# A change to a kernel

A Trainium2 kernel in Tile. Each change is traced through the code before it is run; then its result is given, and at the end why.

## The inputs

From the reference program:

~~~python
D_MODEL = 1024
BATCH = 1
SEQ = 256
DEPTH = 2
RET_HEADS = 4
RET_QK_DIM = 128
RET_V_DIM = 256
RET_CHUNK = 128
SB_HEADS = 8
SB_HEAD_DIM = 128
SB_BLOCK = 128
D_FF = 4 * D_MODEL
ROPE_BASE = 10000.0
NORM_EPS = 1e-6
GN_EPS = 1e-5
RET_QK = RET_HEADS * RET_QK_DIM
RET_V = RET_HEADS * RET_V_DIM
SB_W = SB_HEADS * SB_HEAD_DIM
IN_SIZES = (RET_QK, RET_QK, RET_V, RET_V, SB_W, SB_W, SB_W, D_MODEL, D_MODEL)
D_IN = RET_QK * 2 + RET_V * 2 + SB_W * 3 + D_MODEL * 2
kernel_name = 'hybrid_retention_stickbreaking_gated'
_drawn_inputs = setup_inputs
def setup_inputs(seed: int = 0) -> dict:
    key = jax.random.key(seed)
    ks = jax.random.split(key, 10)
    f32 = jnp.float32
    x = jax.random.normal(ks[0], (BATCH, SEQ, D_MODEL), f32)
    w_in = jax.random.normal(ks[1], (DEPTH, D_MODEL, D_IN), f32) * D_MODEL ** -0.5
    p_ret = jax.random.normal(ks[2], (DEPTH, RET_V, D_MODEL), f32) * RET_V ** -0.5
    p_sb = jax.random.normal(ks[3], (DEPTH, SB_W, D_MODEL), f32) * SB_W ** -0.5
    w_out = jax.random.normal(ks[4], (DEPTH, D_MODEL, D_MODEL), f32) * D_MODEL ** -0.5
    w_up = jax.random.normal(ks[5], (DEPTH, D_MODEL, D_FF), f32) * D_MODEL ** -0.5
    w_down = jax.random.normal(ks[6], (DEPTH, D_FF, D_MODEL), f32) * D_FF ** -0.5
    g_mix = 1.0 + 0.02 * jax.random.normal(ks[7], (DEPTH, D_MODEL), f32)
    g_mlp = 1.0 + 0.02 * jax.random.normal(ks[8], (DEPTH, D_MODEL), f32)
    g_final = 1.0 + 0.02 * jax.random.normal(ks[9], (D_MODEL,), f32)
    return {'x': x, 'w_in': w_in, 'p_ret': p_ret, 'p_sb': p_sb, 'w_out': w_out,
            'w_up': w_up, 'w_down': w_down, 'g_mix': g_mix, 'g_mlp': g_mlp,
            'g_final': g_final}
def setup_inputs(seed=0):
    import zlib
    import numpy as np
    out = dict(_drawn_inputs(seed))
    spreads = {}
    factors = {'g_mix': 2.77, 'g_final': 8.088, 'g_mlp': 2.85}
    for name, (base, spread) in spreads.items():
        noise = np.random.default_rng([zlib.crc32(name.encode()), seed]).standard_normal(out[name].shape)
        drawn = base * np.exp(spread * noise) if base else spread * noise
        out[name] = __import__('jax').numpy.asarray(drawn.astype(out[name].dtype))
    for name, factor in factors.items():
        out[name] = (out[name] * factor).astype(out[name].dtype)
    return out
~~~

## The kernel

This version passes the check below. Lines that stand in the diff are not repeated here, as marked.

~~~python
import math
from contextlib import ExitStack
import numpy as np
import concourse.bass as bass
import concourse.tile as tile
from concourse import mybir
from concourse._compat import with_exitstack
F32 = mybir.dt.float32
F32R = mybir.dt.float32r
BF16 = mybir.dt.bfloat16
AF = mybir.ActivationFunctionType
ALU = mybir.AluOpType
PSUM = bass.MemoryType.PSUM
P = 128
D = 1024
S = 256
DEPTH = 2
KT = D // P
RH = 4
SH = 8
D_FF = 4 * D
NORM_EPS = 1e-6
GN_EPS = 1e-5
NEG = -1e30
OFF = {}
_o = 0
for _n, _w in (("q_r", 512), ("k_r", 512), ("v_r", 1024), ("g_r", 1024), ("q_s", 1024),
               ("k_s", 1024), ("v_s", 1024), ("g_a", 1024), ("g_b", 1024)):
    OFF[_n] = _o
    _o += _w
LOOKAHEAD = 3
WARM = 9
RAW_AHEAD = 2
class WeightStream:
    def __init__(self, nc, pools, units):
        self.nc = nc
        self.raw_pool, self.hi_pool, self.lo_pool = pools
        self.units = units
        self.raw = []
        self.parts = {}
        self.split = 0
        self.pos = 0
    def load(self, pieces=1, between=lambda j: None):
        u = len(self.raw)
        t = self.raw_pool.tile([P, 4, 512], F32, tag="raw", name=f"raw{u}")
        src = self.units[u].rearrange("(k p) n -> p k n", p=P)
        n = 4 // pieces
        for j in range(pieces):
            self.nc.sync.dma_start(out=t[:, j * n:(j + 1) * n, :], in_=src[:, j * n:(j + 1) * n, :])
            between(j)
        self.raw.append(t)
    def _split(self, h):
        src = self.raw[h // 2][:, 2 * (h % 2):2 * (h % 2) + 2, :]
        hi = self.hi_pool.tile([P, 2, 512], F32R, tag="hi", name=f"whi{h}")
        lo = self.lo_pool.tile([P, 2, 512], F32R, tag="lo", name=f"wlo{h}")
        for sl in ((slice(0, 1), slice(1, 2)) if h < 2 else (slice(0, 2),)):
            self.nc.scalar.copy(out=hi[:, sl], in_=src[:, sl])
            self.nc.vector.tensor_tensor(out=lo[:, sl], in0=src[:, sl], in1=hi[:, sl].bitcast(F32),
                                         op=ALU.subtract)
        self.parts[h] = (hi, lo)
    def ahead(self, h):
        while self.split < min(h + 1 + LOOKAHEAD, 2 * len(self.units)):
            while len(self.raw) < min(self.split // 2 + 1 + RAW_AHEAD, len(self.units)):
                self.load()
            self._split(self.split)
            self.split += 1
    def take(self):
        h = self.pos
        self.ahead(h)
        self.pos += 1
        return self.parts.pop(h)
@with_exitstack
def kernel_body(ctx, tc, x, w_in, p_ret, p_sb, w_out, w_up, w_down, g_mix, g_mlp, g_final,
                      c_sq, c_tab, c_decay, out):
    nc = tc.nc
    const = ctx.enter_context(tc.tile_pool(name="const", bufs=1))
    big = ctx.enter_context(tc.tile_pool(name="big", bufs=1))
    raw_pool = ctx.enter_context(tc.tile_pool(name="raw", bufs=3))
    hi_pool = ctx.enter_context(tc.tile_pool(name="hi", bufs=4))
    lo_pool = ctx.enter_context(tc.tile_pool(name="lo", bufs=4))
    wk = ctx.enter_context(tc.tile_pool(name="wk", bufs=2))
    small = ctx.enter_context(tc.tile_pool(name="small", bufs=2))
    psA = ctx.enter_context(tc.tile_pool(name="psA", bufs=4, space=PSUM))
    psB = ctx.enter_context(tc.tile_pool(name="psB", bufs=4, space=PSUM))
    units = []
    def add(w, r0, c0):
        units.append(w[r0:r0 + 512, c0:c0 + 512])
    def add_cols(w, c0, n):
        for c in range(c0, c0 + n, 512):
            add(w, 0, c)
            add(w, 512, c)
    for l in range(DEPTH):
        for n, wd in (("q_s", 1024), ("k_s", 1024), ("v_s", 1024), ("q_r", 512), ("k_r", 512),
                      ("v_r", 1024), ("g_r", 1024), ("g_a", 1024), ("g_b", 1024)):
            add_cols(w_in[l], OFF[n], wd)
        for c in (0, 512):
            for w in (p_sb[l], p_ret[l]):
                add(w, 0, c)
                add(w, 512, c)
        add_cols(w_out[l], 0, D)
        for g in range(4):
            add_cols(w_up[l], g * 1024, 1024)
# ... lines 103 to 109 stand in the diff
    ws = WeightStream(nc, (raw_pool, hi_pool, lo_pool), units)
    tc.keep_in_program_order(nc.scalar.preload_act_table_set("natural_log_exp_and_others"))
    nc.scalar.dma_start(out=gn[0:16, :], in_=g_mix.rearrange("l (k p) -> (l k) p", p=P))
    nc.scalar.dma_start(out=gn[16:32, :], in_=g_mlp.rearrange("l (k p) -> (l k) p", p=P))
# ... lines 114 to 120 stand in the diff
    ws.load(2)
    ws.load()
    cst = const.tile([P, 2, P], F32, name="cst")
    nc.sync.dma_start(out=cst, in_=c_sq[:, 1:3, :])
    tri_f, ones = cst[:, 0, :], cst[:, 1, :]
    tab = const.tile([P, 2, S], F32, name="tab")
    nc.sync.dma_start(out=tab, in_=c_tab)
    dec = const.tile([P, RH + 1, S], F32, name="dec")
    nc.sync.dma_start(out=dec, in_=c_decay)
    warm = wk.tile([P, 512], F32, tag="t2", name="warm").bitcast(BF16)[:, 0:512]
    nc.vector.memset(warm, 0.0)
    wps = psA.tile([P, 512], F32, tag="a", name="wps")
    for _ in range(WARM):
        nc.tensor.matmul(wps, lhsT=warm[:, 0:P], rhs=warm, start=True, stop=True)
    gps = psA.tile([P, 512], F32, tag="a", name="gps")
# ... lines 136 to 152 stand in the diff
        r = small.tile([P, 8], F32, tag="r", name="r")
        nc.gpsimd.tensor_tensor(out=r[:, :n], in0=v[:, :n], in1=half[:, :n], op=ALU.pow)
        return r
    def rstd_rows(r):
        dg = wk.tile([P, 2, S], F32, tag="t1", name="dg")[:, 0, :]
        for t in range(2):
            nc.vector.tensor_scalar(dg[:, t * P:(t + 1) * P], ident, r[:, t:t + 1], None, ALU.mult)
        bc = psB.tile([P, 512], F32, tag="b", name="bc")
        nc.tensor.matmul(bc[:, :S], lhsT=ones, rhs=dg, start=True, stop=True)
# ... lines 162 to 191 stand in the diff
                st = first and kk == 0 and o % 2 == 0
                sp = last and kk == 1
                nc.tensor.matmul(dst, lhsT=whi[:, kk, cols], rhs=ahi, start=st, stop=False,
                                 skip_group_check=True)
                nc.tensor.matmul(dst, lhsT=whi[:, kk, cols], rhs=alo, start=False, stop=False,
                                 skip_group_check=True)
                nc.tensor.matmul(dst, lhsT=wlo[:, kk, cols], rhs=ahi, start=False, stop=sp,
# ... lines 199 to 223 stand in the diff
        t2 = wk.tile([P, 2, S], F32, tag="t2", name="t2")
        nc.vector.tensor_tensor(out=t1, in0=src, in1=cr[:, None, :].to_broadcast([P, 2, S]), op=ALU.mult)
        for a, b in ((0, 64), (64, 0)):
# ... lines 227 to 245 stand in the diff
    trir = const.tile([P, P], F32R, name="trir")
# ... lines 247 to 270 stand in the diff
                rcs = small.tile([P, 2], F32, tag="rcs", name="rcs")
                nc.vector.tensor_scalar(rcs, rc[:, 0:2], P ** -0.5, None, ALU.mult)
                cr = wk.tile([P, S], F32, tag="cr", name="cr", bufs=1)
                sr = wk.tile([P, S], F32, tag="sr", name="sr", bufs=1)
                nc.vector.tensor_tensor(out=cr, in0=tab[:, 0, :], in1=rb, op=ALU.mult)
                nc.vector.tensor_tensor(out=sr, in0=tab[:, 1, :], in1=rb, op=ALU.mult)
# ... lines 277 to 295 stand in the diff
            nc.vector.scalar_tensor_tensor(out=lo, in0=src, scalar=rc[:, t:t + 1], in1=hi.bitcast(F32),
                                           op0=ALU.mult, op1=ALU.subtract)
        banks0 = cols512(half_T, h, norm_tick)
        state["evac"] = lambda: evac_q(0, banks0)
        evac_q(1, cols512(half_T, h, norm_tick))
        rc, rb, rcs = state["rc"], state["rb"], state["rcs"]
# ... lines 302 to 335 stand in the diff
                nc.vector.scalar_tensor_tensor(out=two(dst, w), in0=two(src, w), scalar=rcs[:, t:t + 1],
                                               in1=neg[:, None, 0:w].to_broadcast([P, 2, w]), op0=ALU.mult,
                                               op1=ALU.add)
            e = wk.tile([P, 768], F32, tag="e", name="e")
            nc.scalar.activation(e, z, AF.Abs)
            nc.scalar.activation(e, e, AF.Exp, scale=-1.0)
            nc.scalar.activation(e, e, AF.Ln, bias=1.0)
            nc.vector.scalar_tensor_tensor(out=e, in0=z, scalar=0.0, in1=e, op0=ALU.max, op1=ALU.add)
            sk[i] = (z, parts(e, 768))
        def st1(i):
            z, lp = sk[i]
# ... lines 347 to 379 stand in the diff
                    hd, rem = divmod(i - lag, step)
                    if rem == 0 and 0 <= hd < n:
                        fn(hd)
                yield
        def ticker(gen):
            def tick():
                try:
                    next(gen)
                except StopIteration:
                    pass
            return tick
        tc.keep_in_program_order(nc.scalar.preload_act_table_set("natural_log_exp_and_others"))
# ... lines 392 to 398 stand in the diff
            for i, b in enumerate(banks):
                hd = slice(o + 2 * i, o + 2 * i + 2)
# ... lines 401 to 409 stand in the diff
                nc.scalar.activation(gr[:, t, c * 512:(c + 1) * 512], banks[t], AF.Identity,
                                     scale=rc[:, t:t + 1])
        for _ in sg:
            pass
        for c in range(2):
# ... lines 415 to 421 stand in the diff
            nc.tensor.matmul(sp[:, 0:S], lhsT=qk[:, RH + hd, 0:P], rhs=qk[:, hd, :], start=True, stop=False,
                             skip_group_check=True)
            nc.tensor.matmul(sp[:, S:384], lhsT=qk[:, RH + hd, P:S], rhs=qk[:, hd, P:S], start=False, stop=True,
                             skip_group_check=True)
            sc = wk.tile([P, 768], F32, tag="e", name="sc")[:, 0:384]
            for a, b in ((0, 256), (256, 384)):
                nc.vector.tensor_tensor(out=sc[:, a:b], in0=sp[:, a:b], in1=dec[:, hd, 0:b - a], op=ALU.mult)
            rt[hd] = parts(sc, 384)
        def rt1(hd):
# ... lines 431 to 443 stand in the diff
                nc.vector.bn_stats(out=st[:, t, :], in_=op[:, t * S:(t + 1) * S])
                nc.vector.bn_aggr(out=mv[:, t, :], in_=st[:, t, :])
            r = rstd_col(mv[:, :, 1], 2, GN_EPS, 1.0)
            y = wk.tile([P, 2, S], F32, tag="t2", name="y")
            for t in range(2):
                nc.vector.tensor_scalar(y[:, t, :], op[:, t * S:(t + 1) * S], mv[:, t, 0:1], r[:, t:t + 1],
                                        ALU.subtract, ALU.mult)
            nc.vector.tensor_tensor(out=y, in0=y, in1=gr[:, :, e], op=ALU.mult)
# ... lines 452 to 523 stand in the diff
                bk = banks[t] if c == 0 else psA.tile([P, 512], F32, tag="a", name="bk")
                for k in range(KT):
# ... lines 526 to 536 stand in the diff
                i = 2 + t + c // 256
                nc.scalar.activation(s[:, 0:wd], blk[:, cc], AF.Square, accum_out=ms[:, i:i + 1])
                v = small.tile([P, 1], F32, tag="fv", name="fv")
                nc.vector.tensor_scalar(v, ms[:, i:i + 1], 1.0 / D, ms[:, t:t + 1] if c == 0 else prev,
                                        ALU.mult, ALU.add)
                prev = v
                nc.vector.tensor_tensor(out=xg[t][:, 512 + c:512 + c + wd], in0=blk[:, cc],
# ... lines 544 to 575 stand in the diff
                    nc.vector.scalar_tensor_tensor(
# ... lines 577 to 627 stand in the diff
    sq[:, 0, :] = np.eye(P)
    sq[:, 1, :] = i[:, None] >= i[None, :]
    sq[:, 2, :] = 1.0
    pos = np.arange(S, dtype=np.float32)
    half = P // 2
    inv = (np.float32(10000.0) ** (-np.arange(half, dtype=np.float32) / np.float32(half))).astype(np.float32)
    ang = (pos[None, :] * inv[:, None]).astype(np.float32).astype(np.float64)
    tab = np.zeros((P, 2, S), np.float32)
    tab[:, 0, :] = np.concatenate([np.cos(ang), np.cos(ang)], 0)
    tab[:, 1, :] = np.concatenate([np.sin(ang), -np.sin(ang)], 0)
    dec = np.zeros((P, RH + 1, S), np.float32)
    df = np.arange(S)[None, :] - i[:, None]
    for h in range(RH):
        lg = math.log1p(-2.0 ** (-5 - h))
        dec[:, h, :] = np.where(df >= 0, np.exp(lg * np.maximum(df, 0)) * P ** -0.5, 0.0)
    dec[:, RH, :] = np.where(df > 0, 0.0, NEG)
    return {"sq": sq, "tab": tab, "decay": dec}
_INS = ['x', 'w_in', 'p_ret', 'p_sb', 'w_out', 'w_up', 'w_down', 'g_mix', 'g_mlp', 'g_final']
_OUTS = [((1, 256, 1024), 'float32')]
def kernel(**inputs):
    import concourse.bacc as _bacc
    from concourse.bass_utils import run_bass_kernel_spmd as _run
    nc = _bacc.Bacc("TRN2", target_bir_lowering=False, num_devices=1)
    arrays, args = {}, []
    named = [(n, np.ascontiguousarray(inputs[n])) for n in _INS] + list(_constants().items())
    for name, a in named:
        arrays[f"in_{name}_dram"] = a
        args.append(nc.dram_tensor(f"in_{name}_dram", a.shape, mybir.dt.from_np(a.dtype), kind="ExternalInput").ap())
    for i, (shape, dtype) in enumerate(_OUTS):
        dt = mybir.dt.from_np(np.dtype(dtype))
        args.append(nc.dram_tensor(f"out_{i}_dram", shape, dt, kind="ExternalOutput").ap())
    with tile.TileContext(nc) as tc:
        kernel_body(tc, *args)
    r = _run(nc, [arrays], core_ids=[0])
    return r.results[0]["out_0_dram"]
~~~

## The check

Each version is built for the chip and then run in the instruction-level simulator with its race detector on. The run must end, and the outputs must be finite and agree with the reference within bounds. A version can fail by a data race, a semaphore race, a deadlock, NaN or inf, wrong values, a read of memory that it has not written, or a refusal by the build. The simulator fills memory that was never written with NaN and refuses most reads of bytes that still belong to an earlier tile. Tile gives a tile its slot at its first write; tiles of one tag take their slots in the order in which the code first writes them, while other ready work may be reordered; a deadlock over slots is found when the kernel is built.

## Change 1, to the kernel above

~~~diff
--- before.py
+++ after.py
@@ -103,7 +103,7 @@
             for c in (0, 512):
                 add(w_down[l], g * 1024, c)
                 add(w_down[l], g * 1024 + 512, c)
-    xn = big.tile([P, 2, D], F32, tag="g_r", name="xn")
+    xs = big.tile([P, 2, D], F32, tag="x", name="x")
     xv = x[0].rearrange("(t p) d -> p t d", p=P)
     ident = const.tile([P, P], F32, name="ident")
     gn = const.tile([32, P], F32, name="gn")
@@ -114,7 +114,7 @@
     nc.scalar.dma_start(out=ident, in_=c_sq[:, 0, :])
     def load_x(j):
         c = slice(j * 256, (j + 1) * 256)
-        nc.sync.dma_start(out=xn[:, :, c], in_=xv[:, :, c])
+        nc.sync.dma_start(out=xs[:, :, c], in_=xv[:, :, c])
     load_x(0)
     ws.load(4, lambda j: load_x(j // 2 + 1) if j % 2 == 0 else None)
     load_x(3)
@@ -136,17 +136,26 @@
     nc.tensor.transpose(gps[:, :32], gn, ident[0:32, 0:32])
     gcol = const.tile([P, 32], F32, name="gcol")
     nc.vector.tensor_copy(out=gcol, in_=gps[:, :32])
-    xT = big.tile([P, KT, S], F32, tag="xT", name="xT")
     def split_to(hi, lo, src):
         nc.scalar.copy(out=hi, in_=src)
         nc.vector.tensor_tensor(out=lo, in0=src, in1=hi.bitcast(F32), op=ALU.subtract)
-    def gain_split(hi, lo, k, gi, src=None):
+    def part(a, k, j):
+        return a[k // 2][:, k % 2, j, :]
+    def split_pair(a, k, src):
+        split_to(a[k // 2][:, :, 0, :], a[k // 2][:, :, 1, :], src.rearrange("p (a b) -> p a b", a=2))
+    def gain_split(h, k, gi, src):
         g = gcol[:, gi * 8 + k:gi * 8 + k + 1]
-        src = xT[:, k, :] if src is None else src
-        nc.scalar.activation(hi[:, k, :], src, AF.Identity, scale=g)
-        nc.vector.scalar_tensor_tensor(out=lo[:, k, :], in0=src, scalar=g,
-                                       in1=hi[:, k, :].bitcast(F32), op0=ALU.mult,
+        hi, lo = part(h, k, 0), part(h, k, 1)
+        nc.scalar.activation(hi, src, AF.Identity, scale=g)
+        nc.vector.scalar_tensor_tensor(out=lo, in0=src, scalar=g, in1=hi.bitcast(F32), op0=ALU.mult,
                                        op1=ALU.subtract)
+    def turned(src, f0):
+        tp = psB.tile([P, 512], F32, tag="b", name="tp")
+        for a in range(2):
+            for t in range(2):
+                f = f0 + a * P
+                nc.tensor.transpose(tp[:, a * S + t * P:a * S + (t + 1) * P], src(t)[:, f:f + P], ident)
+        return tp
     def rstd_col(ms, n, eps, scale):
         v = small.tile([P, 8], F32, tag="v", name="v")
         nc.vector.tensor_scalar(v[:, :n], ms, scale, eps, ALU.mult, ALU.add)
@@ -162,30 +171,33 @@
         rb = wk.tile([P, S], F32, tag="rb", name="rb", bufs=1)
         nc.vector.tensor_copy(out=rb, in_=bc[:, :S])
         return rb
-    def square_sum(acc, j):
-        s = wk.tile([P, 512], F32, tag="t2", name="sqs")
-        src = xT[:, 2 * j:2 * j + 2, :].rearrange("p a b -> p (a b)")
-        if j == 0:
-            nc.scalar.activation(acc, src, AF.Square)
-        else:
-            nc.scalar.activation(s, src, AF.Square)
-            nc.vector.tensor_tensor(out=acc, in0=acc, in1=s, op=ALU.add)
-    def col_sums(acc):
-        cs = psB.tile([P, 512], F32, tag="b", name="cs")
-        nc.vector.tensor_tensor(out=acc[:, 0:S], in0=acc[:, 0:S], in1=acc[:, S:512], op=ALU.add)
-        for t in range(2):
-            nc.tensor.matmul(cs[:, 2 * t:2 * t + 2], lhsT=acc[:, t * P:(t + 1) * P], rhs=ones[:, 0:2],
-                             start=(t == 0), stop=(t == 1), skip_group_check=True)
-        return rstd_col(cs[:, 0:4:2], 2, NORM_EPS, 1.0 / D)
-    def at(a, k):
-        return a[k // 2][:, k % 2, :] if isinstance(a, list) else a[:, k, :]
+    class Norm:
+        def __init__(self, gi):
+            self.gi = gi
+            self.ms = small.tile([P, 4], F32, tag="ms4", name="ms4")
+            self.h = paired("h", "h")
+        def squares(self, c):
+            for t in range(2):
+                scr = wk.tile([P, 512], F32, tag="t2", name="scr")
+                nc.scalar.activation(scr, xs[:, t, c * 512:(c + 1) * 512], AF.Square,
+                                     accum_out=self.ms[:, 2 * c + t:2 * c + t + 1])
+        def turn(self, j):
+            tp = turned(lambda t: xs[:, t, :], 2 * j * P)
+            for a in range(2):
+                gain_split(self.h, 2 * j + a, self.gi, tp[:, a * S:(a + 1) * S])
+        def turn_half(self, c):
+            self.turn(2 * c)
+            self.turn(2 * c + 1)
+        def rstd(self):
+            ms0 = small.tile([P, 2], F32, tag="ms0", name="ms0")
+            nc.vector.tensor_tensor(out=ms0, in0=self.ms[:, 0:2], in1=self.ms[:, 2:4], op=ALU.add)
+            return rstd_col(ms0, 2, NORM_EPS, 1.0 / D)
     def flat(a):
         return a.rearrange("p a b -> p (a b)")
-    PASSES = ((0, 0), (0, 1), (1, 0))
     def half_T(banks, k0, act, first, last):
         whi, wlo = ws.take()
         for kk in range(2):
-            ahi, alo = (at(a, k0 + kk) for a in act)
+            ahi, alo = (part(act, k0 + kk, j) for j in range(2))
             for o in range(4):
                 dst = banks[o // 2][:, (o % 2) * S:(o % 2 + 1) * S]
                 cols = slice(o * P, (o + 1) * P)
@@ -199,25 +211,26 @@
                                  skip_group_check=True)
     def half_N(banks, k0, act, first, last):
         whi, wlo = ws.take()
-        ahi, alo = act
-        for kk in range(2):
-            k = k0 + kk
-            for t in range(2):
-                tok = slice(t * P, (t + 1) * P)
-                st = first and kk == 0
-                sp = last and kk == 1
-                nc.tensor.matmul(banks[t], lhsT=ahi[:, k, tok], rhs=whi[:, kk, :], start=st, stop=False)
-                nc.tensor.matmul(banks[t], lhsT=alo[:, k, tok], rhs=whi[:, kk, :], start=False, stop=False)
-                nc.tensor.matmul(banks[t], lhsT=ahi[:, k, tok], rhs=wlo[:, kk, :], start=False, stop=sp)
+        for kk, t in sorted(((kk, t) for kk in range(2) for t in range(2)), key=lambda x: x[last]):
+            ahi, alo = (part(act, k0 + kk, j)[:, t * P:(t + 1) * P] for j in range(2))
+            st = first and kk == 0
+            sp = last and kk == 1
+            nc.tensor.matmul(banks[t], lhsT=ahi, rhs=whi[:, kk, :], start=st, stop=False)
+            nc.tensor.matmul(banks[t], lhsT=alo, rhs=whi[:, kk, :], start=False, stop=False)
+            nc.tensor.matmul(banks[t], lhsT=ahi, rhs=wlo[:, kk, :], start=False, stop=sp)
+    PASSES = ((0, 0), (0, 1), (1, 0))
     def two_banks():
         return [psA.tile([P, 512], F32, tag="a", name="pa") for _ in range(2)]
-    def cols512(fn, act, tick):
+    def cols512(fn, act, tick=None):
         banks = two_banks()
         for i in range(4):
             fn(banks, 2 * i, act, i == 0, i == 3)
+            if later:
+                later.pop(0)()
             if tick is not None:
                 tick()
         return banks
+    later = []
     def rot2(dst, bank, cr, sr):
         src = bank.rearrange("p (h t) -> p h t", h=2)
         t1 = wk.tile([P, 2, S], F32, tag="t1", name="t1")
@@ -227,19 +240,11 @@
             nc.vector.tensor_tensor(out=t2[b:b + 64], in0=src[a:a + 64],
                                     in1=sr[a:a + 64, None, :].to_broadcast([64, 2, S]), op=ALU.mult)
         nc.vector.tensor_tensor(out=dst, in0=t1, in1=t2, op=ALU.add)
-    def hT_tiles():
-        return [big.tile([P, KT, S], F32R, tag=t, name=t) for t in ("hhi", "hlo")]
-    h0 = hT_tiles()
-    tps = []
+    def paired(tag, name):
+        return [big.tile([P, 2, 2, S], F32R, tag=f"{tag}{i}", name=name) for i in range(4)]
+    norm0 = Norm(0)
     for j in range(4):
-        tp = psB.tile([P, 512], F32, tag="b", name="tp")
-        tps.append(tp)
-        for a in range(2):
-            for t in range(2):
-                k = 2 * j + a
-                nc.tensor.transpose(tp[:, a * S + t * P:a * S + (t + 1) * P], xn[:, t, k * P:(k + 1) * P], ident)
-        for a in range(2):
-            gain_split(*h0, 2 * j + a, 0, tp[:, a * S:(a + 1) * S])
+        norm0.turn(j)
         ws.ahead(j - LOOKAHEAD)
     half = const.tile([P, 8], F32, name="half")
     nc.vector.memset(half, -0.5)
@@ -247,24 +252,16 @@
     nc.vector.tensor_copy(out=trir, in_=tri_f)
     onesr = const.tile([P, P], F32R, name="onesr")
     nc.vector.tensor_copy(out=onesr, in_=ones)
-    def first_sums():
-        ms4 = small.tile([P, 4], F32, tag="ms4", name="ms4")
-        ms0 = small.tile([P, 2], F32, tag="ms0", name="ms0")
-        for t in range(2):
-            for c in range(2):
-                scr = wk.tile([P, 512], F32, tag="t2", name="scr")
-                nc.scalar.activation(scr, xn[:, t, c * 512:(c + 1) * 512], AF.Square,
-                                     accum_out=ms4[:, 2 * c + t:2 * c + t + 1])
-        nc.vector.tensor_tensor(out=ms0, in0=ms4[:, 0:2], in1=ms4[:, 2:4], op=ALU.add)
-        for j in range(4):
-            nc.vector.tensor_copy(out=xT[:, 2 * j:2 * j + 2, :].rearrange("p a b -> p (a b)"), in_=tps[j])
-        return rstd_col(ms0, 2, NORM_EPS, 1.0 / D)
-    def mix(l, h, rc_fn):
+    def mix(l, norm):
+        h = norm.h
         state = {"n": 0}
         def norm_tick():
             state["n"] += 1
             if state["n"] == 3:
-                state["rc"] = rc_fn()
+                if l == 0:
+                    norm.squares(0)
+                    norm.squares(1)
+                state["rc"] = norm.rstd()
             if state["n"] == 5:
                 rc = state["rc"]
                 rb = rstd_rows(rc)
@@ -277,19 +274,19 @@
                 state.update(rb=rb, rcs=rcs, cr=cr, sr=sr)
             if state["n"] == 6:
                 state["evac"]()
-        qs = [[big.tile([P, 2, S], F32R, tag=f"q{i}{j}", name="qs") for i in range(4)] for j in range(2)]
+        qs = paired("q", "qs")
         q1 = big.tile([P, SH, P], F32, tag="q1", name="q1")
-        k0 = big.tile([P, 2, SH, P], F32R, tag="k0", name="k0")
-        k1 = big.tile([P, SH, P], F32, tag="k1", name="k1")
-        v0 = big.tile([P, 2, D], F32R, tag="v0", name="v0")
-        v1 = big.tile([P, D], F32, tag="v1", name="v1")
+        k0 = [big.tile([P, 2, 4, P], F32R, tag=f"k{c}", name="k0") for c in range(2)]
+        k1 = [big.tile([P, 4, P], F32, tag=f"k{2 + c}", name="k1") for c in range(2)]
+        v0 = [big.tile([P, 2, 512], F32R, tag=f"v{c}", name="v0") for c in range(2)]
+        v1 = [big.tile([P, 512], F32, tag=f"v{2 + c}", name="v1") for c in range(2)]
         def evac_q(c, banks):
             for i, b in enumerate(banks):
                 hd = 4 * c + 2 * i
                 u = wk.tile([P, 2, S], F32, tag="t1", name="u")
                 nc.vector.tensor_tensor(out=u, in0=b.rearrange("p (h t) -> p h t", h=2),
                                         in1=state["rb"][:, None, :].to_broadcast([P, 2, S]), op=ALU.mult)
-                split_to(qs[0][2 * c + i], qs[1][2 * c + i], u)
+                split_pair(qs, hd, flat(u))
                 nc.scalar.copy(out=q1[:, hd:hd + 2, :], in_=u[:, :, P:S])
         def put_v(hi, lo, src, t):
             nc.scalar.activation(hi, src, AF.Identity, scale=rc[:, t:t + 1])
@@ -302,34 +299,34 @@
         for c in range(2):
             banks = cols512(half_T, h, None)
             for i, b in enumerate(banks):
-                hd = slice(4 * c + 2 * i, 4 * c + 2 * i + 2)
+                hd = slice(2 * i, 2 * i + 2)
                 bv = b.rearrange("p (h t) -> p h t", h=2)
-                split_to(k0[:, 0, hd, :], k0[:, 1, hd, :], bv[:, :, 0:P])
-                nc.scalar.copy(out=k1[:, hd, :], in_=bv[:, :, P:S])
+                split_to(k0[c][:, 0, hd, :], k0[c][:, 1, hd, :], bv[:, :, 0:P])
+                nc.scalar.copy(out=k1[c][:, hd, :], in_=bv[:, :, P:S])
         for c in range(2):
             banks = cols512(half_N, h, None)
-            cols = slice(c * 512, (c + 1) * 512)
-            put_v(v0[:, 0, cols], v0[:, 1, cols], banks[0], 0)
-            nc.scalar.activation(v1[:, cols], banks[1], AF.Identity, scale=rc[:, 1:2])
+            put_v(v0[c][:, 0, :], v0[c][:, 1, :], banks[0], 0)
+            nc.scalar.activation(v1[c], banks[1], AF.Identity, scale=rc[:, 1:2])
         neg = dec[:, RH, :]
         sk = {}
-        sb = [[None] * 4, [None] * 4]
+        sb = [None] * 4
         def parts(src, n):
-            hi = wk.tile([P, 768], F32R, tag="phi", name="phi", bufs=1)[:, 0:n]
-            lo = wk.tile([P, 768], F32R, tag="plo", name="plo", bufs=1)[:, 0:n]
-            split_to(hi, lo, src)
-            return hi, lo
+            a = wk.tile([P, 2, 768], F32R, tag="parts", name="parts", bufs=1)[:, :, 0:n]
+            split_to(a[:, 0, :], a[:, 1, :], src)
+            return a
         def two(a, w):
             return a.rearrange("p (h t) -> p h t", t=w)
         def st0(i):
             z0 = psB.tile([P, 512], F32, tag="b", name="z0")
             z1 = psB.tile([P, 512], F32, tag="b", name="z1")
+            c, r = divmod(2 * i, 4)
             for j in range(2):
                 for n, (a, b) in enumerate(PASSES):
-                    nc.tensor.matmul(z0[:, j * S:(j + 1) * S], lhsT=k0[:, a, 2 * i + j, :], rhs=qs[b][i][:, j, :],
-                                     start=(n == 0 and j == 0), stop=(n == 2 and j == 1), skip_group_check=True)
+                    nc.tensor.matmul(z0[:, j * S:(j + 1) * S], lhsT=k0[c][:, a, r + j, :],
+                                     rhs=part(qs, 2 * i + j, b), start=(n == 0 and j == 0),
+                                     stop=(n == 2 and j == 1), skip_group_check=True)
             for j in range(2):
-                nc.tensor.matmul(z1[:, j * P:(j + 1) * P], lhsT=k1[:, 2 * i + j, :], rhs=q1[:, 2 * i + j, :],
+                nc.tensor.matmul(z1[:, j * P:(j + 1) * P], lhsT=k1[c][:, r + j, :], rhs=q1[:, 2 * i + j, :],
                                  start=(j == 0), stop=(j == 1), skip_group_check=True)
             z = wk.tile([P, 768], F32, tag="z", name="z")
             for dst, src, w, t in ((z[:, 0:512], z0, S, 0), (z[:, 512:768], z1[:, 0:S], P, 1)):
@@ -347,33 +344,32 @@
             c0 = psB.tile([P, 512], F32, tag="b", name="c0")
             c1 = psB.tile([P, 512], F32, tag="b", name="c1")
             for n in range(2):
-                nc.tensor.matmul(c0, lhsT=trir, rhs=lp[n][:, 0:512], start=(n == 0), stop=False,
+                nc.tensor.matmul(c0, lhsT=trir, rhs=lp[:, n, 0:512], start=(n == 0), stop=False,
                                  skip_group_check=True)
-                nc.tensor.matmul(c1[:, 0:S], lhsT=trir, rhs=lp[n][:, 512:768], start=(n == 0), stop=(n == 1))
-                nc.tensor.matmul(two(c0, S)[:, :, P:S], lhsT=onesr, rhs=two(lp[n][:, 512:768], P), start=False,
+                nc.tensor.matmul(c1[:, 0:S], lhsT=trir, rhs=lp[:, n, 512:768], start=(n == 0), stop=(n == 1))
+                nc.tensor.matmul(two(c0, S)[:, :, P:S], lhsT=onesr, rhs=two(lp[:, n, 512:768], P), start=False,
                                  stop=(n == 1), skip_group_check=True)
             w = wk.tile([P, 768], F32, tag="e", name="w")
             nc.vector.tensor_tensor(out=w[:, 0:512], in0=z[:, 0:512], in1=c0, op=ALU.subtract)
             nc.vector.tensor_tensor(out=w[:, 512:768], in0=z[:, 512:768], in1=c1[:, 0:S], op=ALU.subtract)
             nc.scalar.activation(w, w, AF.Exp)
-            whi = wk.tile([P, 512], F32R, tag="whi", name="whi", bufs=1)
-            wlo = wk.tile([P, 512], F32R, tag="wlo", name="wlo", bufs=1)
-            split_to(whi, wlo, w[:, 0:512])
-            sk[i] = (whi, wlo, w)
+            wp = wk.tile([P, 2, 2, S], F32R, tag="wp", name="wp", bufs=1)
+            split_pair([wp], 0, w[:, 0:512])
+            sk[i] = (wp, w)
         def st2(i):
-            w = sk.pop(i)
+            wp, w = sk.pop(i)
             op = psB.tile([P, 512], F32, tag="b", name="op")
+            c, r = divmod(2 * i, 4)
             for j in range(2):
-                e = slice((2 * i + j) * P, (2 * i + j + 1) * P)
+                e = slice((r + j) * P, (r + j + 1) * P)
                 o = j * S
                 for n, (a, b) in enumerate(PASSES):
-                    nc.tensor.matmul(op[:, o:o + S], lhsT=v0[:, a, e], rhs=w[b][:, o:o + S],
+                    nc.tensor.matmul(op[:, o:o + S], lhsT=v0[c][:, a, e], rhs=wp[:, j, b, :],
                                      start=(n == 0 and j == 0), stop=False, skip_group_check=True)
-                nc.tensor.matmul(op[:, o + P:o + S], lhsT=v1[:, e], rhs=w[2][:, 512 + j * P:512 + (j + 1) * P],
+                nc.tensor.matmul(op[:, o + P:o + S], lhsT=v1[c][:, e], rhs=w[:, 512 + j * P:512 + (j + 1) * P],
                                  start=False, stop=(j == 1), skip_group_check=True)
-            for j in range(2):
-                sb[j][i] = big.tile([P, 2, S], F32R, tag=f"q{i}{j}", name="sb")
-            split_to(flat(sb[0][i]), flat(sb[1][i]), op)
+            sb[i] = big.tile([P, 2, 2, S], F32R, tag=f"q{i}", name="sb")
+            split_pair(sb, 2 * i, op)
         def staged(n, step, stages):
             for i in range((n - 1) * step + stages[-1][1] + 1):
                 for fn, lag in reversed(stages):
@@ -392,7 +388,7 @@
         sg = staged(SH // 2, 4, ((st0, 0), (st1, 6), (st2, 9)))
         tick = ticker(sg)
         qk = big.tile([P, 2 * RH, S], F32, tag="qk", name="qk")
-        vr = [big.tile([P, 2, D], F32R, tag=f"vr{j}", name="vr") for j in range(2)]
+        vr = [big.tile([P, 2, 2, S], F32R, tag=f"vr{j}", name="vr") for j in range(RH)]
         gr = big.tile([P, 2, D], F32, tag="g_r", name="gr")
         for o in (0, RH):
             banks = cols512(half_T, h, tick)
@@ -401,9 +397,9 @@
                 rot2(qk[:, hd, :], b, state["cr"], state["sr"])
         for c in range(2):
             banks = cols512(half_N, h, tick)
-            cols = slice(c * 512, (c + 1) * 512)
-            for t in range(2):
-                put_v(vr[0][:, t, cols], vr[1][:, t, cols], banks[t], t)
+            for t in range(2):
+                for j in range(2):
+                    put_v(vr[2 * c + j][:, t, 0, :], vr[2 * c + j][:, t, 1, :], banks[t][:, j * S:(j + 1) * S], t)
         for c in range(2):
             banks = cols512(half_N, h, tick)
             for t in range(2):
@@ -415,7 +411,7 @@
             for t in range(2):
                 blk = gr[:, t, c * 512:(c + 1) * 512]
                 nc.scalar.activation(blk, blk, AF.Silu)
-        rp = [big.tile([P, KT, S], F32R, tag=f"k{j}", name="rp") for j in range(2)]
+        rp = paired("k", "rp")
         rt = {}
         def rt0(hd):
             sp = psB.tile([P, 512], F32, tag="b", name="scp")
@@ -431,13 +427,11 @@
             sc = rt[hd]
             e = slice(hd * S, (hd + 1) * S)
             op = psB.tile([P, 512], F32, tag="b", name="rop")
+            ends = ((0, P, 0, 0), (P, S, S, 0), (S, 384, S, 1))
             for n, (i, j) in enumerate(PASSES):
-                nc.tensor.matmul(op[:, 0:S], lhsT=sc[i][:, 0:P], rhs=vr[j][:, 0, e], start=(n == 0), stop=False,
-                                 skip_group_check=True)
-                nc.tensor.matmul(op[:, S:512], lhsT=sc[i][:, P:S], rhs=vr[j][:, 0, e], start=False, stop=False,
-                                 skip_group_check=True)
-                nc.tensor.matmul(op[:, S:512], lhsT=sc[i][:, S:384], rhs=vr[j][:, 1, e], start=False,
-                                 stop=(n == 2), skip_group_check=True)
+                for a, b, o, t in ends:
+                    nc.tensor.matmul(op[:, o:o + S], lhsT=sc[:, i, a:b], rhs=vr[hd][:, t, j, :],
+                                     start=(n == 0 and a == 0), stop=(n == 2 and t == 1), skip_group_check=True)
             mv = small.tile([P, 2, 2], F32, tag="mv", name="mv")
             st = small.tile([P, 2, 6], F32, tag="st", name="st")
             for t in range(2):
@@ -452,72 +446,59 @@
             rt[hd] = y
         def rt2(hd):
             y = rt.pop(hd)
-            tp = psB.tile([P, 512], F32, tag="b", name="rtp")
-            for a in range(2):
-                for t in range(2):
-                    nc.tensor.transpose(tp[:, a * S + t * P:a * S + (t + 1) * P], y[:, t, a * P:(a + 1) * P], ident)
-            dst = slice(2 * hd, 2 * hd + 2)
-            split_to(flat(rp[0][:, dst, :]), flat(rp[1][:, dst, :]), tp)
+            tp = turned(lambda t: y[:, t, :], 0)
+            split_pair(rp, 2 * hd, tp)
         rg = staged(RH, 3, ((rt0, 0), (rt1, 1), (rt2, 4)))
         tick = ticker(rg)
-        sig = [big.tile([P, KT, S], F32, tag=f"v{i}", name=f"sig{i}") for i in range(2)]
+        sig = [[big.tile([P, 2, 512], F32, tag=f"v{2 * c + t}", name="sig") for t in range(2)] for c in range(2)]
         for i in range(2):
             for c in range(2):
-                banks = cols512(half_T, h, tick)
-                for j, b in enumerate(banks):
-                    k = 4 * c + 2 * j
-                    tmp = wk.tile([P, 2, S], F32, tag="t1", name="gt")
-                    nc.vector.tensor_tensor(out=tmp, in0=b.rearrange("p (h t) -> p h t", h=2),
-                                            in1=rb[:, None, :].to_broadcast([P, 2, S]), op=ALU.mult)
-                    nc.scalar.activation(sig[i][:, k:k + 2, :], tmp, AF.Sigmoid)
+                banks = cols512(half_N, h, tick)
+                for t in range(2):
+                    nc.scalar.activation(sig[c][t][:, i, :], banks[t], AF.Sigmoid, scale=rc[:, t:t + 1])
         for _ in rg:
             pass
-        mhi, mlo = [big.tile([P, KT, S], F32R, tag=f"vr{j}", name="mp") for j in range(2)]
+        mp = paired("vr", "mp")
+        def turn_merged(c, j):
+            split_pair(mp, 4 * c + 2 * j, turned(lambda t: sig[c][t][:, 0, :], 2 * j * P))
         for c in range(2):
-            pb = cols512(half_T, sb, None)
-            for j, b in enumerate(pb):
-                k = 4 * c + 2 * j
-                dst = sig[1][:, k:k + 2, :].rearrange("p a b -> p (a b)")
-                nc.vector.tensor_tensor(out=dst, in0=b, in1=dst, op=ALU.mult)
-            pa = cols512(half_T, rp, None)
-            for j, b in enumerate(pa):
-                k = 4 * c + 2 * j
-                sa = sig[0][:, k:k + 2, :].rearrange("p a b -> p (a b)")
-                sg2 = flat(sig[1][:, k:k + 2, :])
-                nc.vector.tensor_tensor(out=sa, in0=b, in1=sa, op=ALU.mult)
-                nc.vector.tensor_tensor(out=sa, in0=sa, in1=sg2, op=ALU.add)
-                split_to(mhi[:, k:k + 2, :].rearrange("p a b -> p (a b)"),
-                         mlo[:, k:k + 2, :].rearrange("p a b -> p (a b)"), sa)
-        acc = big.tile([P, 512], F32, tag="qk", name="acc")
-        h2 = hT_tiles()
+            pb = cols512(half_N, sb)
+            for t in range(2):
+                nc.vector.tensor_tensor(out=sig[c][t][:, 1, :], in0=pb[t], in1=sig[c][t][:, 1, :], op=ALU.mult)
+            pa = cols512(half_N, rp)
+            for t in range(2):
+                m, gb = (sig[c][t][:, i, :] for i in range(2))
+                nc.vector.tensor_tensor(out=m, in0=pa[t], in1=m, op=ALU.mult)
+                nc.vector.tensor_tensor(out=m, in0=m, in1=gb, op=ALU.add)
+            later.append(lambda c=c: [turn_merged(c, j) for j in range(2)])
+        return residual(mp, Norm(DEPTH + l), last=True)
+    def residual(act, norm, last):
         for c in range(2):
-            banks = cols512(half_T, (mhi, mlo), None)
-            for j, b in enumerate(banks):
-                k = 4 * c + 2 * j
-                dst = xT[:, k:k + 2, :].rearrange("p a b -> p (a b)")
-                nc.vector.tensor_tensor(out=dst, in0=b, in1=dst, op=ALU.add)
-                gain_split(*h2, k, DEPTH + l)
-                gain_split(*h2, k + 1, DEPTH + l)
-                square_sum(acc, k // 2)
-        return h2, acc
-    def last_cols(act, xr):
-        gfin = big.tile([P, D], F32, tag="xT", name="gfin")
+            banks = cols512(half_N, act)
+            for t in range(2):
+                dst = xs[:, t, c * 512:(c + 1) * 512]
+                nc.vector.tensor_tensor(out=dst, in0=banks[t], in1=dst, op=ALU.add)
+            if last:
+                norm.squares(c)
+                later.append(lambda c=c: norm.turn_half(c))
+        return norm
+    def last_cols(act):
+        gfin = big.tile([P, D], F32, tag="g_r", name="gfin")
         nc.scalar.dma_start(out=gfin, in_=g_final.partition_broadcast(P))
         ws_parts = [ws.take() for _ in range(4)]
-        ahi, alo = act
         banks = two_banks()
         ms = small.tile([P, 5], F32, tag="msf", name="msf")
         lo, hi = slice(0, 512), slice(512, D)
         xg = [None, None]
         for t in range(2):
             s = wk.tile([P, 512], F32, tag="t1", name="fs")
-            nc.scalar.activation(s, xr[:, t, lo], AF.Square, accum_out=ms[:, t:t + 1])
+            nc.scalar.activation(s, xs[:, t, lo], AF.Square, accum_out=ms[:, t:t + 1])
             nc.vector.tensor_scalar(ms[:, t:t + 1], ms[:, t:t + 1], 1.0 / D, NORM_EPS, ALU.mult, ALU.add)
-            xg[t] = big.tile([P, D], F32, tag=("v0", "v1")[t], name="xg")
-            nc.vector.tensor_tensor(out=xg[t][:, lo], in0=xr[:, t, lo], in1=gfin[:, lo], op=ALU.mult)
+            xg[t] = big.tile([P, D], F32, tag=f"v{t}", name="xg")
+            nc.vector.tensor_tensor(out=xg[t][:, lo], in0=xs[:, t, lo], in1=gfin[:, lo], op=ALU.mult)
         for t in range(2):
             tok = slice(t * P, (t + 1) * P)
-            blk = xr[:, t, hi]
+            blk = xs[:, t, hi]
             wd = 512 // (t + 1)
             for c in range(0, 512, wd):
                 cc = slice(c, c + wd)
@@ -526,11 +507,12 @@
                     whi, wlo = ws_parts[k // 2]
                     kk = k % 2
                     dst = bk[:, cc]
-                    nc.tensor.matmul(dst, lhsT=ahi[:, k, tok], rhs=whi[:, kk, cc], start=(k == 0),
+                    ahi, alo = part(act, k, 0)[:, tok], part(act, k, 1)[:, tok]
+                    nc.tensor.matmul(dst, lhsT=ahi, rhs=whi[:, kk, cc], start=(k == 0),
                                      stop=False, skip_group_check=True)
-                    nc.tensor.matmul(dst, lhsT=alo[:, k, tok], rhs=whi[:, kk, cc], start=False, stop=False,
+                    nc.tensor.matmul(dst, lhsT=alo, rhs=whi[:, kk, cc], start=False, stop=False,
                                      skip_group_check=True)
-                    nc.tensor.matmul(dst, lhsT=ahi[:, k, tok], rhs=wlo[:, kk, cc], start=False,
+                    nc.tensor.matmul(dst, lhsT=ahi, rhs=wlo[:, kk, cc], start=False,
                                      stop=(k == KT - 1), skip_group_check=True)
                 nc.vector.tensor_tensor(out=blk[:, cc], in0=bk[:, cc], in1=blk[:, cc], op=ALU.add)
                 s = wk.tile([P, 512], F32, tag="t1", name="fs")
@@ -544,32 +526,29 @@
                                         in1=gfin[:, 512 + c:512 + c + wd], op=ALU.mult)
             r = small.tile([P, 8], F32, tag="r", name="r")
             nc.gpsimd.tensor_tensor(out=r[:, 0:1], in0=v, in1=half[:, 0:1], op=ALU.pow)
-            ob = big.tile([P, D], F32, tag=("hhi", "hlo")[t], name="ob")
+            ob = big.tile([P, D], F32, tag=f"h{t}", name="ob")
             nc.scalar.activation(ob[:, 0:384], xg[t][:, 0:384], AF.Identity, scale=r[:, 0:1])
             nc.vector.tensor_scalar(ob[:, 384:512], xg[t][:, 384:512], r[:, 0:1], None, ALU.mult)
             nc.scalar.dma_start(out=out[0, tok, lo], in_=ob[:, lo])
             nc.vector.tensor_scalar(ob[:, hi], xg[t][:, hi], r[:, 0:1], None, ALU.mult)
             nc.sync.dma_start(out=out[0, tok, hi], in_=ob[:, hi])
-    UPTAGS = (("k0", "k1"), ("v0", "v1"), ("vr0", "vr1"), ("k0", "k1"))
-    def mlp(l, h, acc):
+    UPTAGS = ("k", "v", "vr", "k")
+    def mlp(l, norm):
         final = l == DEPTH - 1
+        h = norm.h
+        nnorm = None
         state = {"n": 0}
         def tick():
             state["n"] += 1
             if state["n"] == 3:
-                state["rc"] = col_sums(acc)
+                state["rc"] = norm.rstd()
             if state["n"] == 5:
                 state["rb"] = rstd_rows(state["rc"])
             if state["n"] == 6:
                 state["evac"]()
-        nacc = nh = None
-        if not final:
-            nacc = big.tile([P, 512], F32, tag="qk", name="nacc")
-        xr = None
         for g in range(4):
-            uhi = big.tile([P, KT, S], F32R, tag=UPTAGS[g][0], name="uhi")
-            ulo = big.tile([P, KT, S], F32R, tag=UPTAGS[g][1], name="ulo")
-            def evac_up(c, banks, uhi=uhi, ulo=ulo):
+            up = paired(UPTAGS[g], "up")
+            def evac_up(c, banks, up=up):
                 for j, b in enumerate(banks):
                     k = 4 * c + 2 * j
                     u = wk.tile([P, 512], F32, tag="t1", name="u")
@@ -577,51 +556,27 @@
                         out=u.rearrange("p (h t) -> p h t", h=2), in0=b.rearrange("p (h t) -> p h t", h=2),
                         scalar=0.0, in1=state["rb"][:, None, :].to_broadcast([P, 2, S]), op0=ALU.max, op1=ALU.mult)
                     nc.scalar.activation(u, u, AF.Square)
-                    split_to(uhi[:, k:k + 2, :].rearrange("p a b -> p (a b)"),
-                             ulo[:, k:k + 2, :].rearrange("p a b -> p (a b)"), u)
+                    split_pair(up, k, u)
             banks0 = cols512(half_T, h, tick if g == 0 else None)
             if g == 0:
                 state["evac"] = lambda b=banks0: evac_up(0, b)
             else:
                 evac_up(0, banks0)
             evac_up(1, cols512(half_T, h, tick if g == 0 else None))
-            if final and g == 0:
-                xr = big.tile([P, 2, D], F32, tag="g_r", name="xr")
+            if final and g == 3:
+                banks = cols512(half_N, up)
                 for t in range(2):
-                    for c in range(2):
-                        tp = psB.tile([P, 512], F32, tag="b", name="xtp")
-                        for a in range(4):
-                            nc.tensor.transpose(tp[:, a * P:(a + 1) * P], xT[:, 4 * c + a, t * P:(t + 1) * P], ident)
-                        nc.scalar.copy(out=xr[:, t, c * 512:(c + 1) * 512], in_=tp)
-            if not final:
-                for c in range(2):
-                    banks = cols512(half_T, (uhi, ulo), None)
-                    for j, b in enumerate(banks):
-                        k = 4 * c + 2 * j
-                        dst = xT[:, k:k + 2, :].rearrange("p a b -> p (a b)")
-                        nc.vector.tensor_tensor(out=dst, in0=b, in1=dst, op=ALU.add)
-                        if g == 3:
-                            if nh is None:
-                                nh = hT_tiles()
-                            gain_split(*nh, k, l + 1)
-                            gain_split(*nh, k + 1, l + 1)
-                            square_sum(nacc, k // 2)
+                    dst = xs[:, t, 0:512]
+                    nc.vector.tensor_tensor(out=dst, in0=banks[t], in1=dst, op=ALU.add)
+                last_cols(up)
             else:
-                for c in range(2):
-                    if g == 3 and c == 1:
-                        last_cols((uhi, ulo), xr)
-                        continue
-                    banks = cols512(half_N, (uhi, ulo), None)
-                    for t in range(2):
-                        dst = xr[:, t, c * 512:(c + 1) * 512]
-                        nc.vector.tensor_tensor(out=dst, in0=banks[t], in1=dst, op=ALU.add)
-        return nh, nacc
-    rc_fn = first_sums
-    h = h0
+                if g == 3:
+                    nnorm = Norm(l + 1)
+                residual(up, nnorm, last=g == 3)
+        return nnorm
+    norm = norm0
     for l in range(DEPTH):
-        h, acc = mix(l, h, rc_fn)
-        h, nacc = mlp(l, h, acc)
-        rc_fn = (lambda a: (lambda: col_sums(a)))(nacc)
+        norm = mlp(l, mix(l, norm))
 def _constants():
     i = np.arange(P)
     sq = np.zeros((P, 3, P), np.float32)
~~~

### Trace

1. Inventory, in diff order.
- `xn` (tag `g_r`) becomes `xs` (tag `x`), 8 KiB. The load DMAs write it.
- `xT` goes. New or rewritten helpers are `part`, `split_pair`, `gain_split`, `turned` (PSUM tag `b`).
- `square_sum`, `col_sums` and `at` go. `Norm` adds `ms4`, `ms0`, `scr` and `h = paired("h", "h")`.
- `half_N` is reordered when `last`. `cols512` pops `later`.
- `paired` makes four 4 KiB tiles with tags `f"{tag}{i}"`. `first_sums` goes.
- In `mix`, `qs = paired("q", "qs")`, and k and v split into tags `k0..k3` and `v0..v3`. `parts`, `wp`, `sb` (tags `q{i}`), `vr`, `rp`, `sig` and `mp` change layout.
- The gates and the p_sb, p_ret, w_out and w_down products now use `half_N` into `xs`.
- `last_cols` and `mlp` use the new layouts and tags.

2. Input. `load_x` writes `xs` in 256-column pieces. `norm0.turn(j)` transposes columns `2*j*P` to `2*j*P+255`, which is piece j, into one `b` bank of 512 fp32. Copies out go through `gain_split` on ScalarE and VectorE, both of which may read PSUM. The call `Norm(0)` comes after `def paired`, so the name exists.

3. Does `gain_split` use the right gain? `gn` rows are g_mix l,k in 0..15 and g_mlp in 16..31. `Norm(0)` reads columns 0..7, `Norm(DEPTH + l)` reads 16 or 24 onward, `Norm(l+1)` reads 8 onward. These match the two DMAs into `gn`.

4. `half_N` order. With `last` true the sort key is `x[1]`, so bank 0 takes kk 0 then 1, followed by bank 1. `st = first and kk == 0` is true only for the first call of a group, and there each bank gets one `start`. For each bank, kk=0 still precedes kk=1 and `stop` falls on the last product.

5. Deferred work. After the merge of c=0 the `later` entry is popped after trip 0 of the c=1 `pb` group. The c=1 entry is popped after trip 0 of the first `residual` group. That trip reads `mp` k=0,1. The entry writes `mp[2]` and `mp[3]`, which are read at trips 2 and 3 (k=4..7). Writes precede reads. The same holds for `norm.turn_half(1)`: popped after trip 0 of the next `half_T` group, before k=4.

6. Norm sums. `squares(c)` writes `ms` columns 2c and 2c+1. `rstd` adds 0:2 to 2:4, giving tokens t=0,1. For layer 0, `norm_tick` at n=3 runs both `squares` calls before `norm.rstd()`. For the others, `residual` runs them with `last` true. All four columns are written before the read.

7. Tags of the q tiles. `paired("q", "qs")` yields tags `q0`, `q1`, `q2`, `q3`. The next line is unchanged: `q1 = big.tile([P, SH, P], F32, tag="q1", name="q1")`. The old tags were `q{i}{j}` (`q00` to `q31`), which never equalled `q1`. The pool is `big`, with `bufs=1`. So `qs[1]` and the tile `q1` share one slot. Sizes agree: 2*2*256*4 = 4096 and 8*128*4 = 4096 bytes. Can the two lives be disjoint?

8. Which is first written? `evac_q(0, banks0)` at tick 6:
- i=0, hd=0: `split_pair(qs, 0, ...)` writes `qs[0]`, tag `q0`. Then `nc.scalar.copy(out=q1[:, 0:2, :], ...)` is the first write under tag `q1`, so tile `q1` takes the slot.
- i=1, hd=2: `split_pair(qs, 2, ...)` first writes `qs[1]`. It must wait for the release of tile `q1`, which depends on all accessors of `q1`.

9. Can `q1` be released without `qs[1]`? Its later accessors include:
- the copy into `q1[:, 2:4, :]` from the same `u` as `qs[1]`;
- in `evac_q(1, ...)`, copies into `q1[:, 4:6, :]` and `q1[:, 6:8, :]`;
- in `st0(i)`, `rhs=q1[:, 2 * i + j, :]` up to i=3.

10. Is this truly a cycle, given that ready work may be reordered? `u` has tag `t1` in `wk`, whose default is `bufs=2`. Name the evacuations u0, u1 (c=0) and u2, u3 (c=1). u2 takes a slot once u0 is released. u3 then needs u1's slot, or the one after it in order. u1 is released only after `split_pair` has read it to write `qs[1]`. Thus `qs[1]` write needs `q1` release; release needs the copy to `q1[:, 6:8, :]`; the copy needs u3.

11. A correction on u3: with two slots, u3 could also reuse u2's slot if u2 finished before u1. Then the t1 link alone is not certain, so a further link is needed. The `st0` stages give it. `st0(1)` takes `z0` and `z1` from tag `b` and writes `z` (tag `z`, two slots) from both. `z0` of i=1 needs `rhs=part(qs, 2, b)`, which is `qs[1]`. `st0(2)` and `st0(3)` follow on the tags `b`, `z`, `e` and the single-slot `parts`. The tag `b` holds four banks. With first writes in code order, `z0` of i=1 must be first written before `z0` of i=3 can take a bank, and its first write is the matmul reading `qs[1]`. The last read of `q1` sits in `st0(3)` after that. This link does not depend on the order of releases.

12. The cycle closes: write of `qs[1]` → release of `q1` → `z1` matmul of `st0(3)` → bank of tag `b` taken after `z0` of `st0(1)` → read of `qs[1]` → write of `qs[1]`. It is a slot cycle, found when the kernel is built.

13. Other tags. `k0..k3`: `k0` list c=0,1 on `k0`,`k1`, and `k1` list on `k2`,`k3`, all last read in `st0`; `rp` is written after `sg` is drained. `v0..v3` are last read in `st2`, before `sig`. `vr0..vr3` are last read in `rt1`, before `mp`. `sb[i]` on `q{i}` follows the reads of `qs[i]` in `st0(i)`. No second collision in these.

14. Space in `big`: x 8, g_r 8, h 16, q 16, k 16, v 16, vr 16, qk 8, so 104 KiB. Before it was 108, so the build does not run out through this pool.

15. Layout of the products. `rt1` writes columns 0:256 from keys 0 and 256:512 from keys 0 and 1. `start` occurs only at n=0, a=0 and clears the bank once, which matches the rule of the Trainium skill's PSUM page that one start clears the whole 2 KiB bank. `st2` reads `wp[:, j, b, :]` and `w[:, 512 + j * P:...]`, both as written in `st1`.

16. Weighing. Everything except the q tags closes. The shared tag `q1` is met in `mix` of layer 0, on every schedule, and before any value could be compared. The forecast is that the build reports a deadlock over slots.

Verdict before the run: it deadlocks (chance of passing: 4 in 100).

### Result

The version deadlocked.

~~~text
DeadlockException: Deadlock detected!
Tile qs_195 (needed by I-415, InstTensorCopy from kernel.py::140) is waiting for a slot of tag 'q1' of pool 'big' (bufs=1); all of that tag's slots are held by q1_198.
Tile sig_1647 (needed by I-1763, InstActivation from kernel.py::458) is waiting for a slot of tag 'v0' of pool 'big' (bufs=1); all of that tag's slots are held by v0_203.
Tile sig_1648 (needed by I-1764, InstActivation from kernel.py::458) is waiting for a slot of tag 'v1' of pool 'big' (bufs=1); all of that tag's slots are held by v0_204.
Tile sig_1649 (needed by I-1906, InstActivation from kernel.py::458) is waiting for a slot of tag 'v2' of pool 'big' (bufs=1); all of that tag's slots are held by v1_205.
Tile pa_1908 (needed by I-1914, InstMatmult from kernel.py::218) is waiting for a slot of tag 'a' of pool 'psA' (bufs=4); all of that tag's slots are held by pa_1651, pa_1652, pa_1765, pa_1766.
Tile sig_1650 (needed by I-1907, InstActivation from kernel.py::458) is waiting for a slot of tag 'v3' of pool 'big' (bufs=1); all of that tag's slots are held by v1_206.
Tile whi60_1928 (needed by I-1930, InstTensorCopy from kernel.py::57) is waiting for a slot of tag 'hi' of pool 'hi' (bufs=4); all of that tag's slots are held by whi56_1816, whi57_1832, whi58_1859, whi59_1910.
Tile raw33_2000 (needed by I-2001, InstDMACopy from kernel.py::49) is waiting for a slot of tag 'raw' of pool 'raw' (bufs=3); all of that tag's slots are held by raw30_1814, raw31_1857, raw32_1926.
If the tiles on a line above must be live at the same time, raise bufs= for their tag or give some of them another tag.
  line 614, in kernel: with tile.TileContext(nc) as tc:
~~~

## Trying a fix

Steps 7 to 12 of the trace found this fault. The message's first line is its collision: `qs_195`, which is `qs[1]` from `paired("q", "qs")`, waits in pool `big` for tag `q1`, held by `q1_198`, the tile of the unchanged `q1` line. The `sig`, `pa`, `whi60` and `raw33` lines follow from it. The tile needs its own tag.

~~~diff
--- before.py
+++ after.py
@@ -276,5 +276,5 @@
                 state["evac"]()
         qs = paired("q", "qs")
-        q1 = big.tile([P, SH, P], F32, tag="q1", name="q1")
+        q1 = big.tile([P, SH, P], F32, tag="qb", name="q1")
         k0 = [big.tile([P, 2, 4, P], F32R, tag=f"k{c}", name="k0") for c in range(2)]
         k1 = [big.tile([P, 4, P], F32, tag=f"k{2 + c}", name="k1") for c in range(2)]
~~~

Tag `qb` is used by nothing else printed, so `qs[1]` takes slot `q1` freely and `sb[1]` later follows its reads in `st0(1)`. Pool `big` grows by one 4 KiB tile, from 104 to 108 KiB, the total before the change. What remains is a fault that the deadlock hid: another slot wait, or values outside the bounds in the new layouts. The trace checked those, and no second collision shows. Chance of passing: 88 in 100.

The patched version passed the check.

The run confirms the forecast: with tag `qb` the slot wait is gone, and no second fault was hidden behind it. The patch cures the fault; it adds no ordering and keeps the new layouts whole. It gives up 4 KiB, bringing `big` to the 108 KiB of the kernel before the change. The printed code shows no other place to mend. The patched version was not run on a chip.

## Why change 1 failed

The deciding rule is that tiles of equal tags in one pool share that tag's slots, and no use of the tile that holds a tag's only slot may depend, by data or by the code order of first writes, on the first write of the tile that waits for it. Pool `big` has `bufs=1`, so the tag `q1` has one slot. Before the change the query tags were built as `q{i}{j}`, from `q00` to `q31`, so none of them could equal `q1`.

On a chip. The build stops while the instructions are being ordered, so no program exists and nothing reaches a chip.

The trace in hindsight. The forecast was right. Step 7 decided it by expanding `f"{tag}{i}"` and finding the unchanged `tag="q1"`; steps 8, 9, 11 and 12 carried it to a cycle. The last sentence but one of step 1 is wrong in part: the gates and the p_sb and p_ret products go into `sig`, and only the w_out and w_down products are added into `xs`; the forecast does not rest on it. The `t1` link of step 10 was withdrawn in step 11, and the message lists no wait on `t1`, which fits that withdrawal. The patched version differs from the failing one only in that tag, so its pass bears out the conclusion of steps 13 and 16 that no second collision blocks the build.

To carry over. When a change renames tags or generates them from a prefix and an index, expand every generated tag and compare it with every other tag in the same pool, literal or generated, the unchanged neighbouring lines included. For each match, check that at least one of the tiles that hold the tag's slots has no read or write that depends on the first write of the tile that waits for one; with `bufs=1` a single earlier tile is enough to block.
